# A change to a kernel

A Trainium2 kernel in Tile. Each change is traced through the code before it is run; then its result is given, and at the end why.

## The inputs

From the reference program:

~~~python
D_MODEL = 1024
BATCH = 1
SEQ = 512
DEPTH = 1
DEC_BATCH = 1
DEC_SEQ = 1024
PAST_LEN = 128
HEAD_DIM = 64
N_HEADS_DIL = 8
DIL_WIDTH = N_HEADS_DIL * HEAD_DIM
N_HEADS_GLA = 4
GLA_DK = 64
GLA_DV = 128
GLA_KEY_WIDTH = N_HEADS_GLA * GLA_DK
GLA_WIDTH = N_HEADS_GLA * GLA_DV
GLA_RANK = 16
GLA_TAU = 16.0
GLA_CHUNK = 64
DILATED_PATTERNS = ((128, 1), (512, 4), (2048, 16))
ROT_DIM = HEAD_DIM // 4
ROPE_THETA = 500000.0
D_FF = ((8 * D_MODEL // 3 + 255) // 256) * 256
EPS = 1e-6
NEG_INF = -1e30
PROJ_SPLITS = (DIL_WIDTH, DIL_WIDTH, DIL_WIDTH, GLA_KEY_WIDTH, GLA_KEY_WIDTH, GLA_WIDTH, GLA_WIDTH, 2 * GLA_RANK)
PROJ_WIDTH = sum(PROJ_SPLITS)
PROJ_OFFSETS = tuple(int(o) for o in np.cumsum(PROJ_SPLITS)[:-1])
kernel_name = "hybrid_gla_dilated_encoder"
_drawn_inputs = setup_inputs
def setup_inputs(seed: int = 0) -> dict:
    key = jax.random.key(seed)
    ks = jax.random.split(key, 16)
    f32 = jnp.float32
    nrm = lambda k, shape, scale: jax.random.normal(k, shape, f32) * scale
    gain = lambda k, n: jnp.ones((DEPTH, n), f32) + nrm(k, (DEPTH, n), 0.02)
    return {
        "x_prompt": nrm(ks[0], (BATCH, SEQ, D_MODEL), 1.0),
        "x_sample": nrm(ks[1], (DEC_BATCH, DEC_SEQ, D_MODEL), 1.0),
        "g_mix": gain(ks[2], D_MODEL),
        "w_in": nrm(ks[3], (DEPTH, D_MODEL, PROJ_WIDTH), D_MODEL ** -0.5),
        "w_gate_f": nrm(ks[4], (DEPTH, GLA_RANK, GLA_KEY_WIDTH), GLA_RANK ** -0.5),
        "b_gate_f": nrm(ks[5], (DEPTH, GLA_KEY_WIDTH), 0.1),
        "w_gate_b": nrm(ks[6], (DEPTH, GLA_RANK, GLA_KEY_WIDTH), GLA_RANK ** -0.5),
        "b_gate_b": nrm(ks[7], (DEPTH, GLA_KEY_WIDTH), 0.1),
        "g_gla": gain(ks[8], GLA_DV),
        "w_out": nrm(ks[9], (DEPTH, D_MODEL, D_MODEL), D_MODEL ** -0.5),
        "g_ffn": gain(ks[10], D_MODEL),
        "w_ffn_gate": nrm(ks[11], (DEPTH, D_MODEL, D_FF), D_MODEL ** -0.5),
        "w_ffn_up": nrm(ks[12], (DEPTH, D_MODEL, D_FF), D_MODEL ** -0.5),
        "w_ffn_down": nrm(ks[13], (DEPTH, D_FF, D_MODEL), D_FF ** -0.5),
        "g_final": jnp.ones((D_MODEL,), f32) + nrm(ks[14], (D_MODEL,), 0.02),
    }
def setup_inputs(seed=0):
    import zlib
    import numpy as np
    out = dict(_drawn_inputs(seed))
    spreads = {}
    factors = {'g_mix': 3.054,
     'b_gate_f': 3.951,
     'b_gate_b': 4.172,
     'g_gla': 6.339,
     'g_ffn': 4.206,
     'g_final': 2.873}
    for name, (base, spread) in spreads.items():
        noise = np.random.default_rng([zlib.crc32(name.encode()), seed]).standard_normal(out[name].shape)
        drawn = base * np.exp(spread * noise) if base else spread * noise
        out[name] = __import__('jax').numpy.asarray(drawn.astype(out[name].dtype))
    for name, factor in factors.items():
        out[name] = (out[name] * factor).astype(out[name].dtype)
    return out
~~~

## The kernel

This version passes the check below. Parts that the changes do not touch are left out, as marked.

~~~python
from contextlib import ExitStack
from collections import deque
import numpy as np
import concourse.bass as bass
from concourse import mybir
from concourse.masks import make_identity
F32 = mybir.dt.float32
R32 = mybir.dt.float32r
I32 = mybir.dt.int32
AF = mybir.ActivationFunctionType
ALU = mybir.AluOpType
D = 1024
EPS = 1e-6
SEQS = [(0, 1024), (1024, 512)]
PSUM = bass.MemoryType.PSUM
def f32(ap):
    return ap.bitcast(F32)
def pa_phase(tc, x, w_in, g_mix, w_z, b_z, g_gla, c_bias, c_rope, c_tri, c_msk, catT, bcs, ident):
    nc = tc.nc
    st = ExitStack()
    E = st.enter_context
    sr = ExitStack()
    ER = sr.enter_context
    cst = E(tc.tile_pool(name="pa_c", bufs=1))
    hp = ER(tc.tile_pool(name="pa_h", bufs=8, side="right"))
    wp = ER(tc.tile_pool(name="pa_w", bufs=11, side="right"))
    rp = E(tc.tile_pool(name="pa_raw", bufs=3))
    dp = ER(tc.tile_pool(name="pa_d", bufs=1, side="right"))
    gp = E(tc.tile_pool(name="pa_g", bufs=1))
    tp = E(tc.tile_pool(name="pa_t", bufs=2))
    sp = E(tc.tile_pool(name="pa_s", bufs=3))
    pp = E(tc.tile_pool(name="pa_p", bufs=2))
    sm = E(tc.tile_pool(name="pa_sm", bufs=4))
    pj = E(tc.tile_pool(name="ps_pj", bufs=2, space=PSUM))
    psc = E(tc.tile_pool(name="ps_sc", bufs=2, space=PSUM))
    ptr = E(tc.tile_pool(name="ps_tr", bufs=2, space=PSUM))
    pv_ = E(tc.tile_pool(name="ps_pv", bufs=1, space=PSUM))
    pgl = E(tc.tile_pool(name="ps_gl", bufs=1, space=PSUM))
    V, A, G, PE = nc.vector, nc.scalar, nc.gpsimd, nc.tensor
    mh = cst.tile([128, 1], F32, name="mh")
    one = cst.tile([128, 1], F32, name="one")
    gm = cst.tile([128, 8], F32, name="gm")
    gg = cst.tile([128, 1], F32, name="gg")
    bias = cst.tile([128, 1920], F32, name="bias")
    rope = cst.tile([128, 8, 32], F32, name="rope")
    msk = cst.tile([128, 128], I32, name="msk")
    tri = cst.tile([128, 258], R32, name="tri")
    bz = cst.tile([128, 512], F32, name="bz")
    wz = cst.tile([128, 512], R32, name="wz")
    rstd = cst.tile([128, 12], F32, name="rstd")
    rstd8 = cst.tile([128, 12], F32, name="rstd8")
# ... lines 52 to 54 left out
    def load_consts():
        nc.sync.dma_start(gg, g_gla)
        nc.sync.dma_start(rope, c_rope)
        nc.sync.dma_start(msk, c_msk)
        r = rp.tile([128, 512], F32, tag="raw", name="triraw")
        nc.sync.dma_start(r[:, :258], c_tri)
        A.copy(tri, r[:, :258])
        nc.sync.dma_start(bz, b_z.partition_broadcast(128))
        r = rp.tile([128, 512], F32, tag="raw", name="wzraw")
        V.memset(r, 0.0)
        for i in range(4):
            for d in range(2):
                dst = r[32 * i + 16 * d:32 * i + 16 * d + 16].rearrange("p (h d c) -> p h d c", d=2, c=64)
                nc.sync.dma_start(dst[:, :, d], w_z[d].rearrange("p (h c) -> p h c", c=64))
        A.copy(wz, r)
        V.tensor_tensor(wz[64:128], r[64:128], f32(wz)[64:128], op=ALU.subtract)
        nc.sync.dma_start(bias, c_bias)
    now = [0]
    tasks = {}
    def later(n, fn):
        tasks.setdefault(now[0] + n, []).append(fn)
    hh, hl, xin = {}, {}, {}
    def x_load(s, t):
        T = SEQS[s][0] // 128 + t
        xr = sp.tile([128, D], F32, tag="sc", name="xr")
        nc.sync.dma_start(xr, x[T * 128:(T + 1) * 128, :])
        xin[s, t] = xr
    def x_prep(s, t):
        T = SEQS[s][0] // 128 + t
        xr = xin.pop((s, t))
        h = hp.tile([128, 8, 128], R32, tag="hh", name="hh")
        l = hp.tile([128, 8, 128], R32, tag="hl", name="hl")
        hh[s, t], hl[s, t] = h, l
        for j in range(2):
            p = psc.tile([128, 4, 128], F32, tag="sc", name="pxt")
            for k in range(4):
                PE.transpose(p[:, k, :], xr[:, (4 * j + k) * 128:(4 * j + k + 1) * 128], ident)
            js = slice(4 * j, 4 * j + 4)
            A.copy(h[:, js], p)
            V.tensor_tensor(l[:, js], p, f32(h[:, js]), op=ALU.subtract)
        ss = sm.tile([128, 1], F32, tag="ss", name="ss")
        A.activation(xr, xr, AF.Square, accum_out=ss)
        ms = sm.tile([128, 1], F32, tag="ms", name="ms")
        G.tensor_scalar(ms, ss, 1.0 / D, EPS, op0=ALU.mult, op1=ALU.add)
        G.tensor_tensor(rstd[:, T:T + 1], ms, mh, op=ALU.pow)
        G.tensor_scalar(rstd8[:, T:T + 1], rstd[:, T:T + 1], 0.125, 1.0, op0=ALU.mult, op1=ALU.mult)
    W = {}
    def load_w(s, g, k):
        n = 416 if g == 0 else 384
        r = rp.tile([128, 512], F32, tag="raw", name="wraw")
        nc.sync.dma_start(r[:, :n], w_in[g][:, k, :])
        h = wp.tile([128, 416], R32, tag="wh", name="wh")
        l = wp.tile([128, 416], R32, tag="wl", name="wl")
        A.activation(h[:, :n], r[:, :n], AF.Copy, scale=gm[:, k:k + 1])
        V.scalar_tensor_tensor(l[:, :n], r[:, :n], gm[:, k:k + 1], f32(h)[:, :n], op0=ALU.mult, op1=ALU.subtract)
        W[s, g, k] = (h, l)
    hs = {}
    def gates(s, t, ps):
        t0, S = SEQS[s]
        T = t0 // 128 + t
        g = tp.tile([128, 128], F32, tag="g32", bufs=1, name="g32")
        A.activation(g.rearrange("p (a b) -> p a b", a=4), ps[:, None, 384:416].to_broadcast([128, 4, 32]),
                     AF.Copy, scale=rstd[:, T:T + 1])
        zt = pp.tile([128, 2, 512], F32, tag="pth", name="zt")
        z, m = zt[:, 0], zt[:, 1]
        at = pp.tile([128, 2, 512], R32, tag="ptl", name="lat")
        ah, al = at[:, 0], at[:, 1]
        def a():
            p = ptr.tile([128, 512], F32, tag="tr", name="ptr")
            PE.transpose(p[:, :128], g, ident)
            gs = tp.tile([128, 128], R32, tag="gs", bufs=1, name="gs")
            A.copy(gs, p[:, :128])
            for r in (32, 96):
                V.tensor_tensor(gs[r:r + 32], p[r:r + 32, :128], f32(gs)[r:r + 32], op=ALU.subtract)
            later(2, lambda: b(gs))
        def b(gs):
            p = ptr.tile([128, 512], F32, tag="tr", name="ptr")
            PE.matmul(p, lhsT=gs, rhs=wz, start=True, stop=True)
            V.tensor_tensor(z, p, bz, op=ALU.add)
            V.tensor_scalar(m, z, 0.0, None, op0=ALU.min)
            V.scalar_tensor_tensor(z, m, 2.0, z, op0=ALU.mult, op1=ALU.subtract)
            A.activation(z, z, AF.Exp)
            A.activation(z, z, AF.Ln, bias=one)
            G.tensor_tensor(z, m, z, op=ALU.subtract)
            A.copy(ah, z)
            G.tensor_tensor(al, z, f32(ah), op=ALU.subtract)
            later(6, c)
        def c():
            p = ptr.tile([128, 512], F32, tag="tr", name="ptr")
            for d in range(2):
                v4 = lambda q: q.rearrange("p (h d c) -> p h d c", d=2, c=64)[:, :, d]
                PE.matmul(v4(p), lhsT=tri[:, 128 * d:128 * d + 128], rhs=v4(ah), start=True, stop=False)
                PE.matmul(v4(p), lhsT=tri[:, 128 * d:128 * d + 128], rhs=v4(al), start=False, stop=True)
            A.copy(m, p)
            nc.sync.dma_start(bcs[t0 + t * 128:t0 + t * 128 + 128, :], m)
            p = ptr.tile([128, 512], F32, tag="tr", name="ptr")
            for h in range(4):
                for i, q in enumerate((ah, al)):
                    PE.matmul(p[:, 2 * h:2 * h + 2], lhsT=q[:, 128 * h:128 * h + 128], rhs=tri[:, 256:258],
                              start=(i == 0), stop=(i == 1))
            V.tensor_copy(hs[s][:, :, t, :], p[:, :8].rearrange("p (h c) -> p h c", c=2))
            if t == S // 128 - 1:
                n = t + 1
                r = gp.tile([128, 4, 8], F32, tag="rho", name="rho")
                V.tensor_tensor(r[:, :, :n - 1], hs[s][:, :, 0:n - 1, 1], hs[s][:, :, 1:n, 0], op=ALU.add)
                A.activation(r[:, :, :n - 1], r[:, :, :n - 1], AF.Exp)
                rho[s] = r
        later(1, a)
    rho = {}
    dil = {}
    def d_new(s, g):
        qk = dp.tile([128, 4, 1024], R32, tag="qk", name="qk")
        kl = dp.tile([128, 2, 1024], R32, tag="kl", name="kl")
        v = dp.tile([128, 8, 2, 128], R32, tag="v", name="v")
        dil[s, g] = (qk, kl, v)
    def d_evac(s, g, t, ps):
        T = SEQS[s][0] // 128 + t
        qk, kl, v = dil[s, g]
        a = tp.tile([128, 4, 2, 64], F32, tag="qk32", name="qk32")
        A.activation(a, ps[:, :256].rearrange("p (a d) -> p a d", d=64)[:, :, None, :].to_broadcast([128, 4, 2, 64]),
                     AF.Copy, scale=rstd[:, T:T + 1])
        a = a.rearrange("p a b d -> p (a b) d")
        pv3 = ps[:, 256:384].rearrange("p (h d) -> p h d", d=64)
        A.activation(v[:, t, :, 0:64], pv3, AF.Copy, scale=rstd[:, T:T + 1])
        V.scalar_tensor_tensor(v[:, t, :, 64:128], pv3, rstd[:, T:T + 1], f32(v[:, t, :, 0:64]),
                               op0=ALU.mult, op1=ALU.subtract)
        x16 = a[:, :, 0:16]
        u = tp.tile([128, 8, 16], F32, tag="ru", bufs=1, name="ru")
        w = tp.tile([128, 8, 16], F32, tag="rw", bufs=1, name="rw")
        cs = rope[:, t, :]
        R = G if s == 0 and g == 0 else V
# ... lines 186 to 189 left out
        def tr():
            p = ptr.tile([128, 4, 128], F32, tag="tr", name="ptr")
            for i in range(4):
                PE.transpose(p[:, i, :], a[:, 2 * i:2 * i + 2, :].rearrange("p a b -> p (a b)"), ident)
            sl = slice(t * 128, t * 128 + 128)
            A.copy(qk[:, :, sl], p)
            V.tensor_tensor(kl[:, :, sl], p[:, 2:4], f32(qk[:, 2:4, sl]), op=ALU.subtract)
            V.tensor_tensor(qk[64:128, 0:2, sl], p[64:128, 0:2], f32(qk[64:128, 0:2, sl]), op=ALU.subtract)
        later(4, tr)
    def attend(s, g):
        t0, S = SEQS[s]
# ... lines 201 to 203 left out
        N = len(units)
        scs, pt = {}, {}
        def sc_(j):
            h, t = units[j]
            qs = qk[:, h, t * 128:t * 128 + 128]
            sc = sp.tile([128, 1024], F32, tag="sc", name="sc")
            mx = sm.tile([128, 2], F32, tag="mx", name="mx")
            for c in range(S // 512):
                p = psc.tile([128, 512], F32, tag="sc", name="psc")
# ... lines 213 to 218 left out
            nm = sm.tile([128, 1], F32, tag="nm", name="nm")
# ... lines 220 to 223 left out
            l = sm.tile([128, 1], F32, tag="l", name="l")
            A.activation(sc[:, :S], sc[:, :S], AF.Exp, bias=nm, scale=0.125, accum_out=l)
            rl = sm.tile([128, 1], F32, tag="rl", name="rl")
# ... lines 227 to 229 left out
        def tr_(j):
            sc = scs.pop(j)
            i = j % 2
            if i == 0:
                for jj in range(n // 4):
                    pt[j // 2, jj] = (pp.tile([128, 4, 256], R32, tag="pth", name="pth"),
                                      pp.tile([128, 4, 256], R32, tag="ptl", name="ptl"))
            for jj in range(n // 4):
                p = ptr.tile([128, 4, 128], F32, tag="tr", name="ptr")
# ... lines 239 to 244 left out
        def pv(m):
            h, t = units[2 * m]
            head = 2 * (g // 2) + h
            p = pv_.tile([128, 256], F32, tag="pv", name="pv")
            for k in range(n):
                a, b = pt[m, k // 4]
                PE.matmul(p, lhsT=v[:, k, h, :], rhs=a[:, k % 4, :], start=(k == 0), stop=False)
                PE.matmul(p, lhsT=v[:, k, h, :], rhs=b[:, k % 4, :], start=False, stop=(k == n - 1))
            o = tp.tile([64, 256], F32, tag="oT", name="oT")
            A.copy(o, p[64:128])
            V.tensor_tensor(o, p[0:64], o, op=ALU.add)
            nc.sync.dma_start(catT[64 * head:64 * head + 64, t0 + 128 * t:t0 + 128 * t + 256], o)
# ... lines 257 to 265 left out
    def g_new(s, g):
        d = {}
        for nm in ("qT", "at", "v", "r", "S"):
            d[nm] = gp.tile([128, 8, 128], F32, tag="g" + nm, name="g" + nm)
        gl[s, g] = d
    e_t = {}
    def g_gate(s, g, t):
        t0 = SEQS[s][0]
        hd = g // 2
        e = tp.tile([128, 3, 2, 64], F32, tag="e", name="e")
        nc.sync.dma_start(e[:, 2], bcs[t0 + t * 128:t0 + t * 128 + 128, hd * 128:hd * 128 + 128]
                          .rearrange("t (d c) -> t d c", d=2))
        A.activation(e[:, 0], e[:, 2], AF.Exp)
        A.activation(e[:, 1], e[:, 2], AF.Exp, scale=-1.0)
        e_t[s, g, t] = e
    def g_evac(s, g, t, ps):
        t0, S = SEQS[s]
        T = t0 // 128 + t
# ... lines 284 to 287 left out
        qi = tp.tile([128, 2, 64], F32, tag="qi", name="qi")
        ki = tp.tile([128, 2, 64], F32, tag="ki", name="ki")
# ... lines 290 to 295 left out
        kT = tp.tile([128, 128], F32, tag="kT", name="kT")
        qT = d["qT"][:, t]
        def tr():
            p = ptr.tile([128, 512], F32, tag="tr", name="ptr")
            PE.transpose(p[:, 0:128], qi.rearrange("p a b -> p (a b)"), ident)
            PE.transpose(p[:, 128:256], ki.rearrange("p a b -> p (a b)"), ident)
            A.copy(qT, p[:, 0:128])
            V.tensor_copy(kT, p[:, 128:256])
            later(2, att)
        def att():
            p = pgl.tile([128, 512], F32, tag="gl", name="pgl")
            pb = ptr.tile([128, 512], F32, tag="tr", name="ptr")
# ... lines 308 to 312 left out
            u = gp.tile([128, 8, 128], F32, tag="gu", name="gu") if t == 0 else d["u"]
# ... lines 314 to 325 left out
    def g_scan(s, g):
        n = SEQS[s][1] // 128
        hd = g // 2
        d = gl[s, g]
        u, Sx = d["u"], d["S"]
        r = rho[s]
        for t in range(n - 2, -1, -1):
            G.tensor_scalar(Sx[64:128, t], u[64:128, t + 1], r[64:128, hd, t:t + 1], 1.0, op0=ALU.mult, op1=ALU.mult)
            if t > 0:
                G.tensor_tensor(u[64:128, t], u[64:128, t], Sx[64:128, t], op=ALU.add)
    def g_silu(s, g, c):
        rr = gl[s, g]["r"][:, 4 * c:4 * c + 4].rearrange("p a b -> p (a b)")
        zt = pp.tile([128, 2, 512], F32, tag="pth", name="zt")
        z, m = zt[:, 0], zt[:, 1]
        V.tensor_scalar(m, rr, 0.0, None, op0=ALU.min)
        V.scalar_tensor_tensor(z, m, 2.0, rr, op0=ALU.mult, op1=ALU.subtract)
        A.activation(z, z, AF.Exp)
        A.activation(z, z, AF.Ln, bias=one)
        V.tensor_tensor(z, m, z, op=ALU.subtract)
        A.activation(z, z, AF.Exp)
        G.tensor_tensor(rr, rr, z, op=ALU.mult)
    def g_out(s, g, t):
        t0, S = SEQS[s]
        n = S // 128
        hd = g // 2
        d = gl[s, g]
        p = psc.tile([128, 512], F32, tag="sc", name="pgo")
        PE.matmul(p[:, 0:128], lhsT=d["at"][:, t], rhs=d["v"][:, t], start=True, stop=False)
        r0 = 64 if t == 0 else 0
        r1 = 64 if t == n - 1 else 128
        PE.matmul(p[:, 0:128], lhsT=d["qT"][r0:r1, t], rhs=d["S"][r0:r1, t], start=False, stop=True)
        sq = tp.tile([128, 128], F32, tag="gsq", bufs=4, name="gsq")
        ss = sm.tile([128, 1], F32, tag="ss", name="ss")
        A.activation(sq, p[:, 0:128], AF.Square, accum_out=ss)
        ms = sm.tile([128, 1], F32, tag="ms", name="ms")
        rs = sm.tile([128, 1], F32, tag="rs", name="rs")
        G.tensor_scalar(ms, ss, 1.0 / 128, EPS, op0=ALU.mult, op1=ALU.add)
        G.tensor_tensor(rs, ms, mh, op=ALU.pow)
        V.scalar_tensor_tensor(sq, p[:, 0:128], rs, d["r"][:, t], op0=ALU.mult, op1=ALU.mult)
        def tr():
            p = ptr.tile([128, 512], F32, tag="tr", name="ptr")
            PE.transpose(p[:, 0:128], sq, ident)
            o = tp.tile([128, 128], F32, tag="goT", name="goT")
            A.activation(o, p[:, 0:128], AF.Copy, scale=gg)
            nc.sync.dma_start(catT[512 + 128 * hd:512 + 128 * hd + 128, t0 + 128 * t:t0 + 128 * t + 128], o)
        later(3, tr)
    att = [None, 0.0, 0.0]
    def att_steps():
        if att[0] is None:
            return
        att[2] += att[1]
        while att[2] >= 1.0 and att[0] is not None:
            att[2] -= 1.0
            if next(att[0], "end") == "end":
                att[0] = None
    def att_drain():
        while att[0] is not None:
            if next(att[0], "end") == "end":
                att[0] = None
    def tick():
        for fn in tasks.pop(now[0], ()):
            fn()
        att_steps()
        now[0] += 1
    steps = [(s, g) for s in range(2) for g in range(8)]
    nc.sync.dma_start(gm, g_mix)
    x_load(0, 0)
    for k in range(4):
        load_w(0, 0, k)
    x_load(0, 1)
    x_prep(0, 0)
    for k in range(4, 8):
        load_w(0, 0, k)
    load_consts()
    for si, (s, g) in enumerate(steps):
        t0, S = SEQS[s]
        n = S // 128
        cols = 416 if g == 0 else 384
        nxt = steps[si + 1] if si + 1 < len(steps) else None
        if g == 0:
            hs[s] = gp.tile([128, 4, 8, 2], F32, tag="hs", name="hs")
        if g % 2 == 0:
            d_new(s, g)
        else:
            g_new(s, g)
            g_gate(s, g, 0)
            N = 2 * n + 3
            q = 4 * n
            def start(s=s, g=g, N=N, q=q):
                att[0], att[1], att[2] = attend(s, g - 1), N / (q - 7.0), 0.0
            later(6, start)
        if g % 2 == 0 and si > 0:
            ps_, pg = steps[si - 1]
            m = SEQS[ps_][1] // 128
            later(7, lambda ps_=ps_, pg=pg: g_scan(ps_, pg))
            for c in range(m // 4 - 1, -1, -1):
                later(4, lambda ps_=ps_, pg=pg, c=c: g_silu(ps_, pg, c))
            sp_ = 3 if n == 8 and m == 8 else 2 if m == 4 else 1
            for i in range(m):
                later(9 + sp_ * i, lambda ps_=ps_, pg=pg, t=m - 1 - i: g_out(ps_, pg, t))
        for t in range(n):
            ps = pj.tile([128, 512], F32, tag="pj", name="pj")
            if s == 0 and g == 0:
                if t + 2 < n:
                    x_load(0, t + 2)
            for qd in range(4):
                for k in (2 * qd, 2 * qd + 1):
                    wh, wl = W[s, g, k]
                    a, b = hh[s, t], hl[s, t]
                    for i, (l_, r_) in enumerate(((a, wh), (a, wl), (b, wh))):
                        PE.matmul(ps[:, :cols], lhsT=l_[:, k, :], rhs=r_[:, :cols],
                                  start=(k == 0 and i == 0), stop=(k == 7 and i == 2))
                if s == 0 and g == 0 and qd == 1 and t + 1 < n:
                    x_prep(0, t + 1)
                if qd == 3:
                    if g % 2 == 0:
                        if t == 0:
# ... lines 443 to 445 left out
                        d_evac(s, g, t, ps)
                    else:
                        g_evac(s, g, t, ps)
                        if t + 1 < n:
                            g_gate(s, g, t + 1)
                tick()
                if nxt:
                    j = 4 * (t - (n - 2)) + qd
                    if t == n - 2 and qd >= 1:
                        load_w(*nxt, qd - 1)
                    elif t == n - 1 and qd >= 1:
                        load_w(*nxt, qd + 2)
            if s == 0 and g == 7:
                if 3 <= t < 7:
                    x_load(1, t - 3)
                if t >= 4:
                    x_prep(1, t - 4)
        if nxt:
            for k in (6, 7):
                load_w(*nxt, k)
    att_drain()
    sr.close()
    yield
    s, g = steps[-1]
    while tasks:
        tick()
        yield
    g_scan(s, g)
    g_silu(s, g, 0)
    yield
    yield
    for t in range(3, -1, -1):
        g_out(s, g, t)
        tick()
        yield
        tick()
        yield
    while tasks:
        tick()
        yield
    st.close()
NF = 22
NT = 12
def of_phase(tc, x, catT, w_out, g_ffn, wg, wu, wd, g_fin, y, ident, before):
    nc = tc.nc
    V, A, G, PE = nc.vector, nc.scalar, nc.gpsimd, nc.tensor
    next(before)
    sx = ExitStack()
    so = ExitStack()
    x2p = sx.enter_context(tc.tile_pool(name="of_x2", bufs=1, side="right", reuse_waits="tile"))
    ct = so.enter_context(tc.tile_pool(name="of_ct", bufs=2, side="right", reuse_waits="tile"))
    wo = so.enter_context(tc.tile_pool(name="of_wo", bufs=9, side="right", reuse_waits="tile"))
    x2 = [x2p.tile([128, D], F32, name=f"x2_{i}") for i in range(NT)]
    woh, cat = {}, {}
    def load_wo(half, k):
        raw = ct.tile([128, 512], F32, tag="wraw", name="wraw")
        nc.sync.dma_start(raw, w_out[half, :, k, :])
        h = wo.tile([128, 512], R32, tag="woh", name="woh")
        l = wo.tile([128, 512], R32, tag="wol", name="wol")
        A.copy(h, raw)
        V.tensor_tensor(l, raw, f32(h), op=ALU.subtract)
        woh[half, k] = (h, l)
    def load_cat(half, t):
        raw = ct.tile([128, 8, 128], F32, tag="craw", bufs=1, name="craw")
        nc.sync.dma_start(raw, catT.rearrange("(k p) t -> p k t", p=128)[:, :, t * 128:(t + 1) * 128])
        h = ct.tile([128, 8, 128], R32, tag="ch", name="ch")
        l = ct.tile([128, 8, 128], R32, tag="cl", name="cl")
        A.copy(h, raw)
        V.tensor_tensor(l, raw, f32(h), op=ALU.subtract)
        cat[half, t] = (h, l)
    def o_mm(half, t, ps, k0, k1):
        h, l = cat[half, t]
        for k in range(k0, k1):
            wh, wl = woh[half, k]
            for i, (a, b) in enumerate(((h, wh), (h, wl), (l, wh))):
                PE.matmul(ps, lhsT=a[:, k, :], rhs=b, start=(k == 0 and i == 0), stop=(k == 7 and i == 2))
        if k1 == 8:
            xs = x2[t][:, half * 512:(half + 1) * 512]
            V.tensor_tensor(xs, ps, xs, op=ALU.add)
    load_cat(0, 0)
    for k in range(8):
        load_wo(0, k)
        nc.sync.dma_start(x2[k], x[k * 128:(k + 1) * 128, :])
    load_cat(0, 1)
    for t in range(8, NT):
        nc.sync.dma_start(x2[t], x[t * 128:(t + 1) * 128, :])
    pso = ExitStack()
    pso_p = pso.enter_context(tc.tile_pool(name="ps_o0", bufs=1, space=PSUM)) if False else None
    for _ in before:
        pass
    st = ExitStack()
    E = st.enter_context
    og = E(tc.tile_pool(name="of_g", bufs=2, reuse_waits="tile"))
    small = E(tc.tile_pool(name="of_small", bufs=4, reuse_waits="tile"))
    hpl = E(tc.tile_pool(name="of_h", bufs=1, reuse_waits="tile"))
    psA = E(tc.tile_pool(name="psA", bufs=4, space=PSUM, reuse_waits="tile"))
    psB = E(tc.tile_pool(name="psB", bufs=4, space=PSUM, reuse_waits="tile"))
    mh = small.tile([128, 1], F32, name="mh2", bufs=1)
    V.memset(mh, -0.5)
    hh = [hpl.tile([128, 8, 512], R32, name=f"hh{i}") for i in range(3)]
    hl = [hpl.tile([128, 8, 512], R32, name=f"hl{i}") for i in range(3)]
    gB = og.tile([128, D], F32, tag="g", bufs=1, name="gB")
    nc.sync.dma_start(gB, g_ffn.partition_broadcast(128))
    def rms(t, gain, out):
        ss = small.tile([128, 1], F32, tag="ss", name="ss")
        A.activation(out, x2[t], AF.Square, accum_out=ss)
        ms = small.tile([128, 1], F32, tag="ms", name="ms")
        G.tensor_scalar(ms, ss, 1.0 / D, EPS, op0=ALU.mult, op1=ALU.add)
        r = small.tile([128, 1], F32, tag="rs", name="rs")
        G.tensor_tensor(r, ms, mh, op=ALU.pow)
        V.scalar_tensor_tensor(out, x2[t], r, gain, op0=ALU.mult, op1=ALU.mult)
    h2 = {}
    def o_norm(t):
        h2[t] = og.tile([128, D], F32, tag="h2", bufs=3, name="h2")
        rms(t, gB, h2[t])
    def o_tr(t, j):
        s = h2[t]
        b, o = divmod(t, 4)
        ps = psB.tile([128, 4, 128], F32, tag="b", name="pst")
        for k in range(4):
            PE.transpose(ps[:, k, :], s[:, (4 * j + k) * 128:(4 * j + k + 1) * 128], ident)
        dh = hh[b][:, 4 * j:4 * j + 4, o * 128:(o + 1) * 128]
        dl = hl[b][:, 4 * j:4 * j + 4, o * 128:(o + 1) * 128]
        A.copy(dh, ps)
        V.tensor_tensor(dl, ps, f32(dh), op=ALU.subtract)
    for half in range(2):
        for t in range(NT):
            ps = psA.tile([128, 512], F32, tag="a", name="pso")
            o_mm(half, t, ps, 0, 8)
            nx = half * NT + t + 2
            if nx < 2 * NT:
                load_cat(nx // NT, nx % NT)
            if half == 0 and t == NT - 2:
                load_wo(1, 0)
            if half == 0 and t == NT - 1:
                for k in range(1, 8):
                    load_wo(1, k)
            if half == 1:
                o_norm(t)
                if t >= 2:
                    o_tr(t - 2, 0)
                    o_tr(t - 2, 1)
    so.close()
    sf = ExitStack()
    wp = sf.enter_context(tc.tile_pool(name="fw", bufs=3, side="right", reuse_waits="tile"))
    dp = sf.enter_context(tc.tile_pool(name="fd", bufs=3, side="right", reuse_waits="tile"))
    ap_ = sf.enter_context(tc.tile_pool(name="fa", bufs=2, side="right", reuse_waits="tile"))
    W = {}
    def load_gu(f, which):
        raw = wp.tile([128, 8, 128], F32, tag="raw", name="raw")
        nc.sync.dma_start(raw, (wg if which == 0 else wu)[f])
        h = wp.tile([128, 8, 128], R32, tag="gh", name="gh")
        l = wp.tile([128, 8, 128], R32, tag="gl", name="gl")
        A.copy(h, raw)
        V.tensor_tensor(l, raw, f32(h), op=ALU.subtract)
        W[f, which] = (h, l)
    def load_d(f):
        raw = wp.tile([128, D], F32, tag="raw", name="raw")
        nc.sync.dma_start(raw, wd[f])
        r = []
        for j in range(2):
            h = dp.tile([128, 512], R32, tag="dh", name="dh")
            l = dp.tile([128, 512], R32, tag="dl", name="dl")
            rr = raw[:, j * 512:(j + 1) * 512]
            A.copy(h, rr)
            V.tensor_tensor(l, rr, f32(h), op=ALU.subtract)
            r.append((h, l))
        W[f, 2] = r
    act = {}
    def gu(f, tb, extra=()):
        pss = []
        ex = list(extra)
        for w in range(2):
            ps = psA.tile([128, 512], F32, tag="a", name="psg")
            wh, wl = W[f, w]
            for k in range(8):
                for i, (a, b) in enumerate(((wh, hh), (wh, hl), (wl, hh))):
                    PE.matmul(ps, lhsT=a[:, k, :], rhs=b[tb][:, k, :], start=(k == 0 and i == 0),
                              stop=(k == 7 and i == 2))
                if k in (3, 7) and ex:
                    ex.pop(0)()
            pss.append(ps)
        s = ap_.tile([128, 512], F32, tag="s", name="s")
        A.activation(s, pss[0], AF.Silu)
        V.tensor_tensor(s, pss[1], s, op=ALU.mult)
        h = ap_.tile([128, 512], R32, tag="ah", name="ah")
        l = ap_.tile([128, 512], R32, tag="al", name="al")
        A.copy(h, s)
        V.tensor_tensor(l, s, f32(h), op=ALU.subtract)
        act[f, tb] = (h, l)
    def dn(f, tb):
        h, l = act.pop((f, tb))
        for o in range(4):
            for j in range(2):
                dh, dl = W[f, 2][j]
                ps = psB.tile([128, 512], F32, tag="b", name="psd")
                sl = slice(o * 128, (o + 1) * 128)
                PE.matmul(ps, lhsT=h[:, sl], rhs=dh, start=True, stop=False)
                PE.matmul(ps, lhsT=h[:, sl], rhs=dl, start=False, stop=False)
                PE.matmul(ps, lhsT=l[:, sl], rhs=dh, start=False, stop=True)
                xs = x2[tb * 4 + o][:, j * 512:(j + 1) * 512]
                V.tensor_tensor(xs, ps, xs, op=ALU.add)
            if f == NF - 1:
                t = tb * 4 + o
                out = og.tile([128, D], F32, tag="h2", bufs=3, name="yo")
                rms(t, gF, out)
                nc.sync.dma_start(y[t * 128:(t + 1) * 128, :], out)
    load_gu(0, 0)
    load_gu(0, 1)
    prev = None
    for f in range(NF):
        for tb in range(3):
            if f == 0 and tb == 0:
                gu(f, tb, [lambda t=t, j=j: o_tr(t, j) for t in (NT - 2, NT - 1) for j in range(2)])
                gF = og.tile([128, D], F32, tag="g", bufs=1, name="gF")
                nc.sync.dma_start(gF, g_fin.partition_broadcast(128))
            else:
                gu(f, tb)
            if tb == 0:
                load_d(f)
            if prev:
                dn(*prev)
            prev = (f, tb)
            if f + 1 < NF and tb >= 1:
                load_gu(f + 1, tb - 1)
    dn(*prev)
    sf.close()
    st.close()
    sx.close()
def consts():
    f=np.float32
    d=np.arange(1920)[None,:]-896-np.arange(128)[:,None]
    ad=abs(d)
    m=(ad<=64).astype(int)+((d%4==0)&(ad<=256))+((d%16==0)&(ad<=1024))
# ... lines 680 to 686 left out
    tb=((i[:,None]>=i[None,:]).astype(f)-(i[:,None]>=64).astype(f))/16
# ... lines 688 to 691 left out
def layout_win(w):
# ... lines 693 to 697 left out
    for i in range(4):
# ... lines 699 to 701 left out
        out.append(np.ascontiguousarray(np.concatenate(p,-1)))
        out.append(np.ascontiguousarray(np.concatenate([qa[...,b],ka[...,b],va[...,a],ra[...,a]],-1)))
    return out
def encoder_layer(tc, a, y):
    with tc.tile_pool(name="ident", bufs=1) as c:
        ident = c.tile([128, 128], F32, name="ident")
        make_identity(tc.nc, ident)
        catT = tc.dram_tile([1024, 1536], F32, name="catT")
        bcs = tc.dram_tile([1536, 512], F32, name="bcs")
        with tc.manual_schedule(engines={mybir.EngineType.PE}):
            pa = pa_phase(tc, a["x"], [a[f"w_in{i}"] for i in range(8)], a["g_mix"], a["w_z"], a["b_z"],
                          a["g_gla"], a["c_bias"], a["c_rope"], a["c_tri"], a["c_msk"], catT, bcs, ident)
            of_phase(tc, a["x"], catT, a["w_out"], a["g_ffn"], a["w_gate"], a["w_up"], a["w_down"],
                     a["g_final"], y, ident, pa)
def layout(i):
    x = np.concatenate([i["x_sample"][0], i["x_prompt"][0]], 0)
    bias, rope, tri, msk = consts()
    a = {
        "x": x,
        "g_mix": i["g_mix"][0].reshape(8, 128).T,
        "w_z": np.stack([i["w_gate_f"][0], i["w_gate_b"][0]]),
        "b_z": np.stack([i["b_gate_f"][0].reshape(4, 64), i["b_gate_b"][0].reshape(4, 64)], 1).reshape(512),
        "g_gla": i["g_gla"][0].reshape(128, 1),
        "w_out": i["w_out"][0].reshape(8, 128, 2, 512).transpose(2, 1, 0, 3),
        "g_ffn": i["g_ffn"][0],
        "w_gate": i["w_ffn_gate"][0].reshape(8, 128, 22, 128).transpose(2, 1, 0, 3),
        "w_up": i["w_ffn_up"][0].reshape(8, 128, 22, 128).transpose(2, 1, 0, 3),
        "w_down": i["w_ffn_down"][0].reshape(22, 128, 1024),
        "g_final": i["g_final"],
        "c_bias": bias, "c_rope": rope, "c_tri": tri, "c_msk": msk,
    }
    for j, w in enumerate(layout_win(i["w_in"][0])):
        a[f"w_in{j}"] = w
    return {k: np.ascontiguousarray(v) for k, v in a.items()}
def kernel(**inputs):
# ... lines 737 to 739 left out
    arrays = layout({k: np.asarray(v) for k, v in inputs.items()})
    nc = _bacc.Bacc("TRN2", target_bir_lowering=False, num_devices=1, dynamic_dma_scratch_size=1024)
    args = {
        k: nc.dram_tensor(f"in_{k}", v.shape, mybir.dt.from_np(v.dtype), kind="ExternalInput").ap()
        for k, v in arrays.items()
    }
    y = nc.dram_tensor("out_y", (1536, 1024), F32, kind="ExternalOutput").ap()
# ... lines 747 to 752 left out
~~~

## The check

Each version is built for the chip and then run in the instruction-level simulator with its race detector on. The run must end, and the outputs must be finite and agree with the reference within bounds. A version can fail by a data race, a semaphore race, a deadlock, NaN or inf, wrong values, a read of memory that it has not written, or a refusal by the build. The simulator fills memory that was never written with NaN and refuses most reads of bytes that still belong to an earlier tile. Tile gives a tile its slot at its first write; tiles of one tag take their slots in the order in which the code first writes them, while other ready work may be reordered; a deadlock over slots is found when the kernel is built.

## Change 1, to the kernel above

~~~diff
--- before.py
+++ after.py
@@ -99,9 +99,10 @@
         G.tensor_tensor(rstd[:, T:T + 1], ms, mh, op=ALU.pow)
         G.tensor_scalar(rstd8[:, T:T + 1], rstd[:, T:T + 1], 0.125, 1.0, op0=ALU.mult, op1=ALU.mult)
     W = {}
-    def load_w(s, g, k):
+    def load_w(s, g, k, r=None):
         n = 416 if g == 0 else 384
-        r = rp.tile([128, 512], F32, tag="raw", name="wraw")
+        if r is None:
+            r = rp.tile([128, 512], F32, tag="raw", name="wraw")
         nc.sync.dma_start(r[:, :n], w_in[g][:, k, :])
         h = wp.tile([128, 416], R32, tag="wh", name="wh")
         l = wp.tile([128, 416], R32, tag="wl", name="wl")
@@ -115,10 +116,11 @@
         g = tp.tile([128, 128], F32, tag="g32", bufs=1, name="g32")
         A.activation(g.rearrange("p (a b) -> p a b", a=4), ps[:, None, 384:416].to_broadcast([128, 4, 32]),
                      AF.Copy, scale=rstd[:, T:T + 1])
-        zt = pp.tile([128, 2, 512], F32, tag="pth", name="zt")
-        z, m = zt[:, 0], zt[:, 1]
-        at = pp.tile([128, 2, 512], R32, tag="ptl", name="lat")
-        ah, al = at[:, 0], at[:, 1]
+        bz_, bl_ = (pp, "pth"), (pp, "ptl")
+        if s == 0 and t % 4 == 2:
+            bz_, bl_ = (gp, "gqT"), (gp, "gat")
+        if s == 0 and t % 4 == 3:
+            bz_, bl_ = (gp, "gv"), (gp, "gr")
         def a():
             p = ptr.tile([128, 512], F32, tag="tr", name="ptr")
             PE.transpose(p[:, :128], g, ident)
@@ -128,6 +130,10 @@
                 V.tensor_tensor(gs[r:r + 32], p[r:r + 32, :128], f32(gs)[r:r + 32], op=ALU.subtract)
             later(2, lambda: b(gs))
         def b(gs):
+            zt = bz_[0].tile([128, 2, 512], F32, tag=bz_[1], name="zt")
+            z, m = zt[:, 0], zt[:, 1]
+            at = bl_[0].tile([128, 2, 512], R32, tag=bl_[1], name="lat")
+            ah, al = at[:, 0], at[:, 1]
             p = ptr.tile([128, 512], F32, tag="tr", name="ptr")
             PE.matmul(p, lhsT=gs, rhs=wz, start=True, stop=True)
             V.tensor_tensor(z, p, bz, op=ALU.add)
@@ -138,8 +144,8 @@
             G.tensor_tensor(z, m, z, op=ALU.subtract)
             A.copy(ah, z)
             G.tensor_tensor(al, z, f32(ah), op=ALU.subtract)
-            later(6, c)
-        def c():
+            later(9 if s == 0 else 6, lambda: c(m, ah, al))
+        def c(m, ah, al):
             p = ptr.tile([128, 512], F32, tag="tr", name="ptr")
             for d in range(2):
                 v4 = lambda q: q.rearrange("p (h d c) -> p h d c", d=2, c=64)[:, :, d]
@@ -153,12 +159,12 @@
                     PE.matmul(p[:, 2 * h:2 * h + 2], lhsT=q[:, 128 * h:128 * h + 128], rhs=tri[:, 256:258],
                               start=(i == 0), stop=(i == 1))
             V.tensor_copy(hs[s][:, :, t, :], p[:, :8].rearrange("p (h c) -> p h c", c=2))
-            if t == S // 128 - 1:
-                n = t + 1
-                r = gp.tile([128, 4, 8], F32, tag="rho", name="rho")
-                V.tensor_tensor(r[:, :, :n - 1], hs[s][:, :, 0:n - 1, 1], hs[s][:, :, 1:n, 0], op=ALU.add)
-                A.activation(r[:, :, :n - 1], r[:, :, :n - 1], AF.Exp)
-                rho[s] = r
+            if t == 0:
+                rho[s] = gp.tile([128, 4, 8], F32, tag="rho", name="rho")
+            else:
+                r = rho[s][:, :, t - 1]
+                V.tensor_tensor(r, hs[s][:, :, t - 1, 1], hs[s][:, :, t, 0], op=ALU.add)
+                A.activation(r, r, AF.Exp)
         later(1, a)
     rho = {}
     dil = {}
@@ -388,14 +394,17 @@
         att_steps()
         now[0] += 1
     steps = [(s, g) for s in range(2) for g in range(8)]
+    x_load(0, 0)
     nc.sync.dma_start(gm, g_mix)
-    x_load(0, 0)
-    for k in range(4):
-        load_w(0, 0, k)
-    x_load(0, 1)
     x_prep(0, 0)
-    for k in range(4, 8):
-        load_w(0, 0, k)
+    big = [pp.tile([128, 2, 512], F32, tag="pth", name="wraw2") for _ in range(2)]
+    raws = [None, None, big[0][:, 0], big[0][:, 1], big[1][:, 0], big[1][:, 1], None, None]
+    for k in range(8):
+        load_w(0, 0, k, raws[k])
+        if k == 2:
+            x_load(0, 1)
+    x_prep(0, 1)
+    x_load(0, 2)
     load_consts()
     for si, (s, g) in enumerate(steps):
         t0, S = SEQS[s]
@@ -422,21 +431,31 @@
                 later(4, lambda ps_=ps_, pg=pg, c=c: g_silu(ps_, pg, c))
             sp_ = 3 if n == 8 and m == 8 else 2 if m == 4 else 1
             for i in range(m):
-                later(9 + sp_ * i, lambda ps_=ps_, pg=pg, t=m - 1 - i: g_out(ps_, pg, t))
+                later((10 if m == 8 else 9) + sp_ * i, lambda ps_=ps_, pg=pg, t=m - 1 - i: g_out(ps_, pg, t))
+        def mm(ps, t, k):
+            wh, wl = W[s, g, k]
+            a, b = hh[s, t], hl[s, t]
+            for i, (l_, r_) in enumerate(((a, wh), (a, wl), (b, wh))):
+                PE.matmul(ps[:, :cols], lhsT=l_[:, k, :], rhs=r_[:, :cols],
+                          start=(k == 0 and i == 0), stop=(k == 7 and i == 2))
+        first = {}
+        if si == 0:
+            for t in range(2):
+                first[t] = pj.tile([128, 512], F32, tag="pj", name="pj")
+            for k in range(8):
+                for t in range(2):
+                    mm(first[t], t, k)
         for t in range(n):
-            ps = pj.tile([128, 512], F32, tag="pj", name="pj")
+            ps = first[t] if t in first else pj.tile([128, 512], F32, tag="pj", name="pj")
             if s == 0 and g == 0:
-                if t + 2 < n:
-                    x_load(0, t + 2)
+                if t + 3 < n:
+                    x_load(0, t + 3)
             for qd in range(4):
-                for k in (2 * qd, 2 * qd + 1):
-                    wh, wl = W[s, g, k]
-                    a, b = hh[s, t], hl[s, t]
-                    for i, (l_, r_) in enumerate(((a, wh), (a, wl), (b, wh))):
-                        PE.matmul(ps[:, :cols], lhsT=l_[:, k, :], rhs=r_[:, :cols],
-                                  start=(k == 0 and i == 0), stop=(k == 7 and i == 2))
-                if s == 0 and g == 0 and qd == 1 and t + 1 < n:
-                    x_prep(0, t + 1)
+                if t not in first:
+                    for k in (2 * qd, 2 * qd + 1):
+                        mm(ps, t, k)
+                if s == 0 and g == 0 and qd == 1 and t + 2 < n:
+                    x_prep(0, t + 2)
                 if qd == 3:
                     if g % 2 == 0:
                         if t == 0:
@@ -465,7 +484,7 @@
                 load_w(*nxt, k)
     att_drain()
     sr.close()
-    yield
+    yield pj
     s, g = steps[-1]
     while tasks:
         tick()
@@ -489,50 +508,60 @@
 def of_phase(tc, x, catT, w_out, g_ffn, wg, wu, wd, g_fin, y, ident, before):
     nc = tc.nc
     V, A, G, PE = nc.vector, nc.scalar, nc.gpsimd, nc.tensor
-    next(before)
+    pj = next(before)
     sx = ExitStack()
     so = ExitStack()
-    x2p = sx.enter_context(tc.tile_pool(name="of_x2", bufs=1, side="right", reuse_waits="tile"))
+    xr_p = sx.enter_context(tc.tile_pool(name="of_xr", bufs=1, side="right", reuse_waits="tile"))
     ct = so.enter_context(tc.tile_pool(name="of_ct", bufs=2, side="right", reuse_waits="tile"))
-    wo = so.enter_context(tc.tile_pool(name="of_wo", bufs=9, side="right", reuse_waits="tile"))
-    x2 = [x2p.tile([128, D], F32, name=f"x2_{i}") for i in range(NT)]
+    wo = so.enter_context(tc.tile_pool(name="of_wo", bufs=1, side="right", reuse_waits="tile"))
+    x2 = [xr_p.tile([128, D], F32, name=f"x2_{i}") for i in range(2)]
     woh, cat = {}, {}
-    def load_wo(half, k):
-        raw = ct.tile([128, 512], F32, tag="wraw", name="wraw")
-        nc.sync.dma_start(raw, w_out[half, :, k, :])
-        h = wo.tile([128, 512], R32, tag="woh", name="woh")
-        l = wo.tile([128, 512], R32, tag="wol", name="wol")
+    def load_wo(k):
+        raw = ct.tile([128, D], F32, tag="wraw", bufs=1, name="wraw")
+        nc.sync.dma_start(raw, w_out[k])
+        h = wo.tile([128, D], R32, name=f"woh{k}")
+        l = wo.tile([128, D], R32, name=f"wol{k}")
         A.copy(h, raw)
         V.tensor_tensor(l, raw, f32(h), op=ALU.subtract)
-        woh[half, k] = (h, l)
-    def load_cat(half, t):
+        woh[k] = (h, l)
+    def load_cat(t):
         raw = ct.tile([128, 8, 128], F32, tag="craw", bufs=1, name="craw")
         nc.sync.dma_start(raw, catT.rearrange("(k p) t -> p k t", p=128)[:, :, t * 128:(t + 1) * 128])
         h = ct.tile([128, 8, 128], R32, tag="ch", name="ch")
         l = ct.tile([128, 8, 128], R32, tag="cl", name="cl")
         A.copy(h, raw)
         V.tensor_tensor(l, raw, f32(h), op=ALU.subtract)
-        cat[half, t] = (h, l)
-    def o_mm(half, t, ps, k0, k1):
-        h, l = cat[half, t]
+        cat[t] = (h, l)
+    def o_mm(t, ps, k0, k1):
+        h, l = cat[t]
         for k in range(k0, k1):
-            wh, wl = woh[half, k]
+            wh, wl = woh[k]
             for i, (a, b) in enumerate(((h, wh), (h, wl), (l, wh))):
-                PE.matmul(ps, lhsT=a[:, k, :], rhs=b, start=(k == 0 and i == 0), stop=(k == 7 and i == 2))
+                for j in range(2):
+                    PE.matmul(ps[j], lhsT=a[:, k, :], rhs=b[:, j * 512:(j + 1) * 512],
+                              start=(k == 0 and i == 0), stop=(k == 7 and i == 2))
         if k1 == 8:
-            xs = x2[t][:, half * 512:(half + 1) * 512]
-            V.tensor_tensor(xs, ps, xs, op=ALU.add)
-    load_cat(0, 0)
-    for k in range(8):
-        load_wo(0, k)
-        nc.sync.dma_start(x2[k], x[k * 128:(k + 1) * 128, :])
-    load_cat(0, 1)
-    for t in range(8, NT):
+            for j in range(2):
+                xs = x2[t][:, j * 512:(j + 1) * 512]
+                V.tensor_tensor(xs, ps[j], xs, op=ALU.add)
+    load_cat(0)
+    load_wo(0)
+    load_wo(1)
+    for t in range(2):
         nc.sync.dma_start(x2[t], x[t * 128:(t + 1) * 128, :])
-    pso = ExitStack()
-    pso_p = pso.enter_context(tc.tile_pool(name="ps_o0", bufs=1, space=PSUM)) if False else None
+    for k in range(2, 8):
+        load_wo(k)
+    load_cat(1)
+    work = [(t, k) for t in range(2) for k in range(8)]
+    ps = None
+    nb = 0
     for _ in before:
-        pass
+        nb += 1
+        if nb > 2 and work:
+            t, k = work.pop(0)
+            if k == 0:
+                ps = [pj.tile([128, 512], F32, tag="pj", name="pso") for _ in range(2)]
+            o_mm(t, ps, k, k + 1)
     st = ExitStack()
     E = st.enter_context
     og = E(tc.tile_pool(name="of_g", bufs=2, reuse_waits="tile"))
@@ -542,9 +571,12 @@
     psB = E(tc.tile_pool(name="psB", bufs=4, space=PSUM, reuse_waits="tile"))
     mh = small.tile([128, 1], F32, name="mh2", bufs=1)
     V.memset(mh, -0.5)
-    hh = [hpl.tile([128, 8, 512], R32, name=f"hh{i}") for i in range(3)]
-    hl = [hpl.tile([128, 8, 512], R32, name=f"hl{i}") for i in range(3)]
+    x2 += [hpl.tile([128, D], F32, name=f"x2_{i}") for i in range(2, NT)]
+    hh = [hpl.tile([128, 8, 512], R32, name=f"hh{i}") for i in range(2)]
+    hl = [hpl.tile([128, 8, 512], R32, name=f"hl{i}") for i in range(2)]
     gB = og.tile([128, D], F32, tag="g", bufs=1, name="gB")
+    for t in range(2, 4):
+        nc.sync.dma_start(x2[t], x[t * 128:(t + 1) * 128, :])
     nc.sync.dma_start(gB, g_ffn.partition_broadcast(128))
     def rms(t, gain, out):
         ss = small.tile([128, 1], F32, tag="ss", name="ss")
@@ -568,28 +600,34 @@
         dl = hl[b][:, 4 * j:4 * j + 4, o * 128:(o + 1) * 128]
         A.copy(dh, ps)
         V.tensor_tensor(dl, ps, f32(dh), op=ALU.subtract)
-    for half in range(2):
-        for t in range(NT):
-            ps = psA.tile([128, 512], F32, tag="a", name="pso")
-            o_mm(half, t, ps, 0, 8)
-            nx = half * NT + t + 2
-            if nx < 2 * NT:
-                load_cat(nx // NT, nx % NT)
-            if half == 0 and t == NT - 2:
-                load_wo(1, 0)
-            if half == 0 and t == NT - 1:
-                for k in range(1, 8):
-                    load_wo(1, k)
-            if half == 1:
-                o_norm(t)
-                if t >= 2:
-                    o_tr(t - 2, 0)
-                    o_tr(t - 2, 1)
+    for t, k in work:
+        if k == 0:
+            ps = [pj.tile([128, 512], F32, tag="pj", name="pso") for _ in range(2)]
+        o_mm(t, ps, k, k + 1)
+    for t in range(2):
+        o_norm(t)
+    for t in range(2, NT):
+        if t == 2:
+            load_cat(2)
+        if t + 1 < NT:
+            load_cat(t + 1)
+        if t + 2 < NT:
+            nc.sync.dma_start(x2[t + 2], x[(t + 2) * 128:(t + 3) * 128, :])
+        ps = [psA.tile([128, 512], F32, tag="a", name="pso") for _ in range(2)]
+        o_mm(t, ps, 0, 8)
+        if t < 8:
+            o_norm(t)
+        if t - 2 < 8:
+            o_tr(t - 2, 0)
+            o_tr(t - 2, 1)
     so.close()
     sf = ExitStack()
     wp = sf.enter_context(tc.tile_pool(name="fw", bufs=3, side="right", reuse_waits="tile"))
     dp = sf.enter_context(tc.tile_pool(name="fd", bufs=3, side="right", reuse_waits="tile"))
     ap_ = sf.enter_context(tc.tile_pool(name="fa", bufs=2, side="right", reuse_waits="tile"))
+    h3 = sf.enter_context(tc.tile_pool(name="of_h3", bufs=1, side="right", reuse_waits="tile"))
+    hh.append(h3.tile([128, 8, 512], R32, name="hh2"))
+    hl.append(h3.tile([128, 8, 512], R32, name="hl2"))
     W = {}
     def load_gu(f, which):
         raw = wp.tile([128, 8, 128], F32, tag="raw", name="raw")
@@ -597,7 +635,7 @@
         h = wp.tile([128, 8, 128], R32, tag="gh", name="gh")
         l = wp.tile([128, 8, 128], R32, tag="gl", name="gl")
         A.copy(h, raw)
-        V.tensor_tensor(l, raw, f32(h), op=ALU.subtract)
+        G.tensor_tensor(l, raw, f32(h), op=ALU.subtract)
         W[f, which] = (h, l)
     def load_d(f):
         raw = wp.tile([128, D], F32, tag="raw", name="raw")
@@ -608,7 +646,7 @@
             l = dp.tile([128, 512], R32, tag="dl", name="dl")
             rr = raw[:, j * 512:(j + 1) * 512]
             A.copy(h, rr)
-            V.tensor_tensor(l, rr, f32(h), op=ALU.subtract)
+            G.tensor_tensor(l, rr, f32(h), op=ALU.subtract)
             r.append((h, l))
         W[f, 2] = r
     act = {}
@@ -655,8 +693,13 @@
     prev = None
     for f in range(NF):
         for tb in range(3):
-            if f == 0 and tb == 0:
-                gu(f, tb, [lambda t=t, j=j: o_tr(t, j) for t in (NT - 2, NT - 1) for j in range(2)])
+            if f == 0 and tb < 2:
+                ts = range(8 + 2 * tb, 10 + 2 * tb)
+                for t in ts:
+                    o_norm(t)
+                gu(f, tb, [lambda t=t, j=j: o_tr(t, j) for t in ts for j in range(2)])
+            elif f == 0 and tb == 2:
+                gu(f, tb)
                 gF = og.tile([128, D], F32, tag="g", bufs=1, name="gF")
                 nc.sync.dma_start(gF, g_fin.partition_broadcast(128))
             else:
@@ -722,7 +765,7 @@
         "w_z": np.stack([i["w_gate_f"][0], i["w_gate_b"][0]]),
         "b_z": np.stack([i["b_gate_f"][0].reshape(4, 64), i["b_gate_b"][0].reshape(4, 64)], 1).reshape(512),
         "g_gla": i["g_gla"][0].reshape(128, 1),
-        "w_out": i["w_out"][0].reshape(8, 128, 2, 512).transpose(2, 1, 0, 3),
+        "w_out": i["w_out"][0].reshape(8, 128, 1024),
         "g_ffn": i["g_ffn"][0],
         "w_gate": i["w_ffn_gate"][0].reshape(8, 128, 22, 128).transpose(2, 1, 0, 3),
         "w_up": i["w_ffn_up"][0].reshape(8, 128, 22, 128).transpose(2, 1, 0, 3),
~~~

### Trace

1. The diff, in order.
   - `load_w` takes an optional raw buffer `r`.
   - `gates`: `zt` and `lat` are now created in `b`. For s=0 they use `pp` tags pth/ptl when t%4 is 0 or 1, `gp` tags gqT/gat when t%4==2, and gv/gr when t%4==3. `c` moves from `later(6)` to `later(9)` for s=0, and rho is built column by column.
   - Start-up: `big` tiles of tag pth serve as raw weights, and the x loads and preps are reordered.
   - `g_out` delay is 10 instead of 9 when m==8. The `mm` helper is added, and `first` holds two pj tiles filled k by k.
   - `yield pj`; `of_phase` issues o_mm steps between yields, using pj. w_out is whole-width, and x2 is split over two pools.
   - The norm and transpose order changes, hh[2]/hl[2] move to pool `of_h3`, some subtractions move to GpSimd, and the host layout of w_out changes.

2. Start-up raws. Two pth tiles give four halves of [128,512] for k=2..5; `rp` (3 buffers) serves k=0,1,6,7. Each half is written by its DMA over `[:, :416]` and read over the same columns. The next pth user is `zt` of t=0 in `b`, which waits for the release. No unwritten columns are read.

3. x ring. Tag sc in `sp` has 3 buffers. Tiles 0, 1, 2 are loaded, with preps 0 and 1 ahead of load 2. In the loop, t=0 loads 3 and preps 2, t=1 loads 4 and preps 3, and t=5 preps 7 (load 7 came at t=4). Every prep follows its load and `xin` is keyed correctly.

4. `first`. Two pj tiles occupy both banks. Per tile, start is set only at k=0,i=0 and stop at k=7,i=2. Each tile has a bank of its own, so interleaving them by k clears no other group's has_written bits. The Trainium skill's PSUM page confines the clear to one bank's quadrants. The t=2 tile needs the evacuation of t=0, which is issued at t=0 qd=3 and so precedes it.

5. Gates timing for s=0. `now` rises once per qd, so projection tile t has ticks 4t..4t+3. `gates` reads `ps[:,384:416]`, which is filled only when g==0. The call site is in the left-out lines 443-445, but it takes this ps, which pj's two slots bound to about qd=3, so it is traced at tick 4t+3. Then `later(1, a)` gives 4t+4, `later(2, ...)` runs b at 4t+6, and `later(9, ...)` runs c at 4t+15.
   - t=0: b at 6, c at 15, tag pth. t=1: b 10, c 19. t=4: b 22, c 31. t=5: b 26, c 35. The pth slots are free each time.
   - t=2: b 14, c 23. t=6: b 30, c 39, tags gqT/gat.
   - t=3: b 18, c 27. t=7: b 34, c 43, tags gv/gr.

6. Do the t=7 tiles collide with the new owners of gv and gr? `g_new(0,1)` at tick 32 makes `gp.tile([128, 8, 128], F32, tag="g" + nm)` for nm "v" and "r", giving exactly the tags gv and gr. `gp` has `bufs=1`. Both shapes are 4096 bytes per partition, so size is no issue; the single slot is.
   The slot is given at first write. `zt` of t=7 is first written at tick 34 by `V.tensor_tensor(z, p, bz, ...)`. The first evacuation of g=1 is `g_evac(0,1,0)` at t=0 qd=3, tick 35, after that. So zt(7) holds gv, and lat(7) holds gr.

7. When are those released? The last uses are in `c` at tick 43: `PE.matmul(v4(p), ... rhs=v4(ah))`, the al matmuls, `A.copy(m, p)`, the DMA of m into bcs, and after them the matmuls with `rhs=tri[:, 256:258]`, which read ah and al as `lhsT`. Tick 43 is g=1, t=2, qd=3, and `mm` of that qd is issued before `tick()`.

8. What does PE issue between 35 and 43? PE is under `tc.manual_schedule(engines={PE})`, so its instructions keep the code's order. Ticks 36-39 hold the g=1 t=1 projection, in the second pj slot. Tick 40 opens t=2 with `pj.tile(...)`, whose first matmul needs the slot of g=1 t=0. All 24 matmuls of t=2 precede c(7) in that order.

9. Is the pj slot of g=1 t=0 released without gv and gr? Its 384 columns carry q, k, v and r (layout_win concatenates qa, ka, va, ra). `d["v"][:, t]` and `d["r"][:, t]` are later read by g_out and g_silu, and their source is ps. The writing lines are in a left-out part of g_evac. No intermediate tile for v or r is printed (only qi, ki, kT and e), so these writes read ps directly. They need gv and gr, which wait for c(7). The second pj slot, g=1 t=1, cannot supply a slot either: its v goes to the same gv tile.
   The cycle: the t=2 matmul waits for pj slot 0; that slot waits for the v/r evacuation of t=0; that evacuation waits for zt(7)/lat(7) to be released; the release waits for c(7)'s matmuls, which sit behind the t=2 matmul on PE. Reordering on ScalarE, VectorE or GpSimd cannot break it, since no link is a choice of theirs.

10. Would the older delay matter? With 6 ticks, c(7) would be at 40, still after the first t=2 matmuls. In the earlier code those tiles lived in pth/ptl, which g_evac never writes, so the cycle is new. The gqT/gat pair of t=6 has c at 39, before tick 40. Its qT copy belongs to a delayed `tr`, so that pair does not close this cycle through pj.

11. rho. `rho[s]` is created at t==0, and column t-1 is written from hs columns t-1 and t after both copies. For s=1 the first write is at c of t=1, tick 16 of that step, after the `g_scan(0,7)` reader at tick 7. That order holds.

12. The tail of phase one. The 16 o_mm steps need at least 18 yields to finish before `st.close()`. The visible yields are the remaining tasks, 2, 8, and about 2 more; the first count depends on left-out delays. A leftover step would write a pj tile after its pool closed. This stays open, and it lies far later than step 9.

13. Space in the FFN, in KiB: right is 8 (xr) + 36 (fw) + 12 (fd) + 12 (fa) + 32 (h3) = 100; left is 16 (og) + 40 + 64 (hpl) = 120. With ident at 512 bytes and small at 13 x 32 = 416 bytes, that is 225280 + 928 = 226208 bytes. With `dynamic_dma_scratch_size=1024` out of 229376, 228352 remain. The old phase had 48+60 right and 112 left, the same 220 KiB, so it fits.

14. Phase two data. x2[2], x2[3] are loaded first and x2[t+2] at trip t, up to 11. o_norm(8..11) and their transposes occur inside gu(0,0) and gu(0,1), ahead of tb=2, which reads hh[2]. gF replaces gB after the last norm. The GpSimd subtractions read and write SBUF only, which is legal. The host w_out (8,128,1024) matches `w_out[k]`.

15. Weighing. The slot cycle at ticks 34 to 43 is met on every schedule that keeps PE in code order, and it comes before the open point of step 12. The remaining doubt is the hidden v/r evacuation lines. The forecast is a deadlock over slots gv/gr and pj, found while the kernel is built.

Verdict before the run: it deadlocks (chance of passing: 9 in 100).

### Result

The version deadlocked.

~~~text
DeadlockException: Deadlock detected!
Tile gv_1014 (needed by I-1068, InstActivation from kernel.py::300) is waiting for a slot of tag 'gv' (without tag= or offset=, a tile's tag is its name) of pool 'pa_g' (bufs=1); all of that tag's slots are held by zt_1046.
Tile wh_2154 (needed by I-2156, InstActivation from kernel.py::109) is waiting for a slot of tag 'wh' (without tag= or offset=, a tile's tag is its name) of pool 'pa_w' (bufs=11); all of that tag's slots are held by wh_1002, wh_1008, wh_2001, wh_2013, wh_2072, wh_821, wh_845, wh_896, wh_921, wh_945, wh_996.
Tile wraw_2215 (needed by I-2216, InstDMACopy from kernel.py::106) is waiting for a slot of tag 'raw' of pool 'pa_raw' (bufs=3); all of that tag's slots are held by wraw_2152, wraw_2185, wraw_2209.
Tile pj_1179 (needed by I-1180, InstMatmult from kernel.py::439) is waiting for a slot of tag 'pj' (without tag= or offset=, a tile's tag is its name) of pool 'ps_pj' (bufs=2); all of that tag's slots are held by pj_1021, pj_1102.
Tile e_1461 (needed by I-1462, InstDMACopy from kernel.py::282) is waiting for a slot of tag 'e' (without tag= or offset=, a tile's tag is its name) of pool 'pa_t' (bufs=2); all of that tag's slots are held by e_1134, e_1273.
If the tiles on a line above must be live at the same time, raise bufs= for their tag or give some of them another tag.
  line 790, in kernel: with _tile.TileContext(nc) as tc:
~~~

## Trying a fix

Step 9's cycle: gv_1014, needed by I-1068, waits for zt_1046, the `zt` of t=7. pj_1179 waits behind pj_1021 and pj_1102, so PE cannot reach c(7). The repair can keep t=7 out of gv/gr and end it before attention takes pth/ptl, likely at the original tick 40.

~~~diff
--- before.py
+++ after.py
@@ -120,5 +120,5 @@
         if s == 0 and t % 4 == 2:
             bz_, bl_ = (gp, "gqT"), (gp, "gat")
-        if s == 0 and t % 4 == 3:
+        if s == 0 and t == 3:
             bz_, bl_ = (gp, "gv"), (gp, "gr")
         def a():
@@ -145,5 +145,5 @@
             A.copy(ah, z)
             G.tensor_tensor(al, z, f32(ah), op=ALU.subtract)
-            later(9 if s == 0 else 6, lambda: c(m, ah, al))
+            later(9 if s == 0 and t < 7 else 6, lambda: c(m, ah, al))
         def c(m, ah, al):
             p = ptr.tile([128, 512], F32, tag="tr", name="ptr")
~~~

At tick 34 the pth/ptl pair of t=4 is free since tick 31, and c(7) at tick 40 follows c(6) at 39, so rho stays in order. The gv/gr slots are free from tick 27, so g_evac can release its pj slot. Attention takes pth/ptl no earlier than its first step after tick 38. The pool sizes are unchanged. The chief risk is the open count of yields in the tail, which this deadlock could have hidden. Chance of passing: 76 in 100.

The patched version passed the check.

The run confirms that the two edits remove the cycle; the patched version was not run on a chip. It cures the fault. It gives up the gv/gr loan and three ticks of delay, both for t=7 only. Neither edit was tested alone. When attention first takes pth/ptl rests on left-out lines, as the try's "likely" says. Step 12's yield count stays unknown. t=6 keeps gqT/gat until its `c` at tick 39; how much room that leaves before `tr` and `att` of `g_evac(0,1,0)` need `qT` and `at` rests on left-out lines.

## Why change 1 failed

The rule that decides the case is stated in the check: a tile gets its slot at its first write, not where the code creates it. With `bufs=1`, the tile of `g_new(0,1)`, created at tick 32, therefore holds nothing when `b` writes at tick 34.

Before the change `zt` and `lat` were created in `pp` under pth/ptl for each t, tags that `g_evac` does not need.

On a chip. The build stops while the instructions are being ordered, so no program exists and nothing reaches a chip.

The trace in hindsight. The forecast was right, and by the real cause. Steps 6 to 9 decided it. Their ticks 34, 35, 40 and 43 recount correctly.

Step 14 is false in "o_norm(8..11) and their transposes occur inside gu(0,0) and gu(0,1)": `o_norm(t)` is called before `gu(f, tb, [...])`, and only the transposes run inside it.

Steps 5 and 9 rested on left-out lines, the call site of `gates` and the v/r evacuation. The message confirms an Activation that needs gv; it does not mention gr. Step 12's doubt did no harm: the patched version keeps the test `nb > 2` and passed, though the run does not show how many yields there were.

To carry over. When a scratch tile borrows another tile's tag, list every loop index the condition selects and compare its last use with the first write of the tile that takes the slot next. Then check whether that last use sits, on an engine with fixed order, behind work that needs that write.
